# A change to a kernel

A Trainium2 kernel in raw Bass. Each change is traced through the code before it is run; then its result is given, and at the end why.

## The inputs

From the reference program:

~~~python
D_MODEL = 1024
BATCH = 1
SEQ = 256
DEPTH = 2
SC_WIDTH = D_MODEL // 2
SC_KERNEL = 3
MLA_HEADS = 8
MLA_NOPE = 64
MLA_ROPE = 32
MLA_V = 64
MLA_Q_RANK = 384
MLA_KV_RANK = 256
ROPE_BASE = 10000.0
Q_BLOCK = 128
IN_COLS = 3 * SC_WIDTH + MLA_Q_RANK + MLA_KV_RANK + MLA_ROPE
MIX_WIDTH = SC_WIDTH + MLA_HEADS * MLA_V
CONF_KERNEL = 31
CONF_WIDTH = D_MODEL
D_FF = 4 * D_MODEL
N_EVEN = (DEPTH + 1) // 2
N_ODD = DEPTH // 2
EPS = 1e-6
DEPTH_2 = 1
HEAD_DIM = 64
ROPE_THETA = 10000.0
NORM_EPS = 1e-6
NEG_INF = -1e30
DIFF_HEADS = 4
DIFF_V_DIM = 2 * HEAD_DIM
DIFF_WIDTH = DIFF_HEADS * DIFF_V_DIM
NSA_HEADS = 8
NSA_KV_GROUPS = 2
NSA_HEADS_PER_GROUP = NSA_HEADS // NSA_KV_GROUPS
NSA_WIDTH = NSA_HEADS * HEAD_DIM
KV_COLS = NSA_KV_GROUPS * HEAD_DIM
CMP_BLOCK = 32
CMP_STRIDE = 16
CMP_HIDDEN = 4 * HEAD_DIM
SLC_BLOCK = 64
SLC_TOPK = 16
WINDOW = 512
NSA_Q_BLOCK = 64
N_BRANCHES = 3
MIX_WIDTH_2 = DIFF_WIDTH + NSA_WIDTH
_drawn_inputs = setup_inputs
def setup_inputs(seed=0):
    out = dict(first_inputs(seed))
    for name, value in second_inputs(seed + 1).items():
        if name != "x":
            out[name + "_2"] = value
    return out
def setup_inputs(seed=0):
    import zlib
    import numpy as np
    out = dict(_drawn_inputs(seed))
    spreads = {}
    factors = {'even_q_norm': 8.0,
     'even_kv_norm': 7.534,
     'odd_b_pw1': 3.904,
     'odd_ln_b': 4.138,
     'lambda_q1_2': 200.0,
     'lambda_q2_2': 8.0,
     'lambda_k2_2': 8.0,
     'diff_subln_2': 3.244,
     'k_cmp_pos_2': 64.0,
     'v_cmp_pos_2': 4.585,
     'ffn_post_norm_2': 3.014,
     'lambda_k1_2': 8.0,
     'k_cmp_w1_2': 5.223,
     'k_cmp_w2_2': 5.025}
    for name, (base, spread) in spreads.items():
        noise = np.random.default_rng([zlib.crc32(name.encode()), seed]).standard_normal(out[name].shape)
        drawn = base * np.exp(spread * noise) if base else spread * noise
        out[name] = jnp.asarray(drawn.astype(out[name].dtype))
    for name, factor in factors.items():
        out[name] = (out[name] * factor).astype(out[name].dtype)
    return out
~~~

## The kernel

This version passes the check below. Parts that the changes do not touch are left out, as marked.

~~~python
from contextlib import ExitStack
import numpy as np
import concourse.bass as bass
from concourse import mybir
F32 = mybir.dt.float32
F32R = mybir.dt.float32r
BF16 = mybir.dt.bfloat16
I32 = mybir.dt.int32
ALU = mybir.AluOpType
ACT = mybir.ActivationFunctionType
AX = mybir.AxisListType.X
ds = bass.ds
P = 128
T = 256
M = T // P
D = 1024
KD = D // P
# ... lines 18 to 21 left out
NOPE, VD, NH = 64, 64, 8
QKD = NOPE + ROPE
A_COLS = QR + KVR + ROPE
MLP_BLOCKS = 4096 // 512
TAPS = 31
CONV_PAD = TAPS // 2
FFT = 128
VALID = FFT - TAPS + 1
# ... lines 30 to 32 left out
HD = 64
DH = 4
# ... lines 35 to 37 left out
PIECE = 2048
RING = 4
# ... lines 40 to 44 left out
C_WIN = 600
C_END = 632
# ... lines 47 to 74 left out
    half = np.arange(1, FFT // 2)
# ... lines 76 to 84 left out
        at = m * P + tok - (VALID * blk - CONV_PAD)
        inside = (at >= 0) & (at < FFT)
        c[:, C_FWD + i * P:C_FWD + (i + 1) * P] = np.where(inside[:, None], wave(is_sin, at), 0.0)
    both = np.arange(FFT) < FFT - 2
    for i, (m, blk) in enumerate(INV):
        at = m * P + tok - VALID * blk
# ... lines 91 to 105 left out
FIRST = {}
_n = 0
for _name, _count in STAGES:
    FIRST[_name] = _n
# ... lines 110 to 115 left out
        self.eng, self.sem, self.count, self.turn, self.per = eng, sem, 0, None, 0
    def link(self, ins):
        self.count += 1
        ins.then_inc(self.sem, 1)
        self.eng.wait_ge(self.sem, self.count if self.turn is None else self.turn * self.per + self.count)
    def enter(self, turn, per):
        self.turn, self.per, self.at = turn, per, self.count
# ... lines 123 to 125 left out
        self.turn = None
def two_blocks(nc, a, out):
    with ExitStack() as ctx:
# ... lines 129 to 131 left out
        def S(name):
            if name not in sems:
                sems[name] = ctx.enter_context(nc.semaphore(name))
            return sems[name]
        raw = [sb(f"raw{i}", [P, PIECE]) for i in range(RING)]
        w_hi = [sb(f"w_hi{i}", [P, PIECE], F32R) for i in range(RING)]
        w_lo = [sb(f"w_lo{i}", [P, PIECE], F32R) for i in range(RING)]
        x = sb("x_res", [P, M, D])
        act_hl = sb("act_hl", [P, KD, 2 * T], F32R)
        hl2 = sb("hl2", [P, 5, 2 * T], F32R)
        nrm = sb("nrm", [P, M, D])
        gain = [sb(f"gain{i}", [P, D]) for i in range(4)]
        cst = sb("cst", [P, C_END])
# ... lines 145 to 150 left out
        def AR(at, *dims, p=P, p0=0):
            n = int(np.prod(dims))
            v = arena[p0:p0 + p, at:at + n]
            if len(dims) == 2:
                return v.rearrange("p (a b) -> p a b", a=dims[0])
            if len(dims) == 3:
                return v.rearrange("p (a b c) -> p a b c", a=dims[0], b=dims[1])
            if len(dims) == 4:
                return v.rearrange("p (a b c d) -> p a b c d", a=dims[0], b=dims[1], c=dims[2])
            return v
# ... lines 161 to 186 left out
        bias_pw2, bias_dw = bias_rest[:, 0:512], bias_rest[:, 512:1024]
        sel = hl2[:, 4, 0:2 * P].rearrange("p (i t) -> p i t", i=2)
# ... lines 189 to 195 stand in the diff
        nqT = AR(5120, 4, T)
        kT2 = AR(6144, 4, 2, T)
        dv = AR(8192, M, 512)
        vsw = AR(9216, M, 2, 128)
        od = AR(9728, 8, P)
        t1, t2 = nrm[:, 0, :], nrm[:, 1, :]
        kcv = hl2[:, :, :].rearrange("p a b -> p (a b)")[:, 0:1088].rearrange("p (a i w) -> p a i w", a=2, i=2)
        vsel = nrm[:, 1, 0:512].rearrange("p (h d) -> p h d", h=8)
        pcT = nrm[:, 1, 512:768]
        pcm = nrm[:, 1, 768:1024].rearrange("p (m h n) -> p m h n", m=2, h=8)
        pc = nrm[:, 0, 0:256].rearrange("p (a h m n) -> p a h m n", a=2, h=4, m=2)
        hidrep = nrm[:, 0, 256:512].rearrange("p (c h n) -> p c h n", c=2, h=8)
        hid_kv = nrm[:, 0, 512:632]
        hidc, hidv = (hid_kv[:, 60 * i:60 * i + 60].rearrange("p (c n) -> p c n", c=2) for i in range(2))
        hid_th = nrm[:, 0, 640:760]
        hpre = nrm[0:67, 1, 512:1024].rearrange("p (a n) -> p a n", a=2)
        kcT = nrm[:, 0, 896:926]
        w2k = sb("w2k", [P, 2, 2, HD])
        w2v = sb("w2v", [P, 2, HD])
# ... lines 215 to 217 left out
        lamn = sb("lamn", [P, 1])
# ... lines 219 to 231 left out
        nmx = [st[:, 72 + 4 * i:76 + 4 * i] for i in range(2)]
        rsum = [st[:, 80 + 4 * i:84 + 4 * i] for i in range(2)]
        rinv = [st[:, 88 + 4 * i:92 + 4 * i] for i in range(2)]
        cf = [st[:, 96 + 4 * i:100 + 4 * i] for i in range(2)]
# ... lines 236 to 246 left out
        ps = ctx.enter_context(nc.psum_tensor("ps", [P, 8, 512], F32))
        ACC, UP = 0, 4
# ... lines 249 to 251 left out
        def tall_out(bank, m, width=1024):
            return ps[:, bank + 2 * m:bank + 2 * m + 2, :].rearrange("p b n -> p (b n)")[:, 0:width]
        def turned(bank, k0, n):
            v = ps[:, bank:bank + 4, :].rearrange("p b (h t) -> p (b h) t", h=2)
# ... lines 256 to 261 stand in the diff
            return ps[64 * par:64 * par + 64, ACC + 2:ACC + 4, :].rearrange("p a (i q) -> p a i q", q=2)[:, :, :, par]
        pos_cols = col[:, 0, VC["kpos"]:VC["kpos"] + 32].rearrange("p (a j) -> p a j", a=2)
# ... lines 264 to 272 left out
        w_in_2, w_out_2 = view_k(a["w_in_2"][0]), view_k(a["w_out_2"][0])
        cmp1 = [view_k(a["k_cmp_w1_2"][0]), view_k(a["v_cmp_w1_2"][0])]
        w_gate, w_up, w_down = view_k(a["w_gate_2"][0]), view_k(a["w_up_2"][0]), view_k(a["w_down_2"][0])
        piece = {}
# ... lines 277 to 289 left out
        for b in range(4):
            for h in range(2):
                piece[FIRST["pw1"] + 2 * b + h] = (4, 512, [
                    pw1[:, 4 * h:4 * h + 4, g, 256 * b:256 * b + 256] for g in range(2)])
# ... lines 294 to 300 stand in the diff
        def slot_of(n):
            return n % RING if n < FIRST["ffn"] else (n - FIRST["ffn"]) % FF_RING
# ... lines 303 to 318 left out
        with nc.Block() as block:
            @block.sync
            def _(sp):
                def load(n):
# ... lines 323 to 326 left out
                    for i, src in enumerate(srcs):
                        part = w // len(srcs)
                        sp.dma_start(dst[:, :, i * part:(i + 1) * part], src).then_inc(S(f"landed{slot_of(n)}"), 16)
# ... lines 330 to 437 left out
                def hi(n):
                    gp.wait_ge(S(f"landed{slot_of(n)}"), landed_at(n))
                    if n >= back(n):
                        gp.wait_ge(S("pe_piece"), n - back(n) + 1)
                    w = width_of(n)
                    gp.tensor_scalar(w_hi[slot_of(n)][:, 0:w], raw[slot_of(n)][:, 0:w], 1.0, 0.0,
                                     ALU.mult, ALU.add).then_inc(S("w_hi"), 1)
# ... lines 445 to 539 left out
            def _(dve):
# ... lines 541 to 549 left out
                def lo_until(n):
                    while cursor[0] <= min(n, N_PIECES - 1):
                        lo(cursor[0])
                        cursor[0] += 1
                def lo_half(n, half):
                    assert cursor[0] == n
                    w = width_of(n) // 2
                    c = slice(half * w, (half + 1) * w)
                    dve.wait_ge(S("w_hi"), n + 1)
                    ins = tt(w_lo[slot_of(n)][:, c], raw[slot_of(n)][:, c], w_hi[slot_of(n)][:, c].bitcast(F32),
                             ALU.subtract)
                    if half == 0:
                        link(ins)
                    else:
                        ins.then_inc(S("w_split"), 1)
                        cursor[0] = n + 1
                def piece_done(n, turn=0, per=0):
                    dve.wait_ge(S("pe_piece"), turn * per + n + 1)
                def act_lo(src, k0, n, count, scale=1.0):
                    dve.wait_ge(S("act_hi"), count)
                    dst, high = act_hl[:, k0:k0 + n, T:2 * T], act_hl[:, k0:k0 + n, 0:T].bitcast(F32)
                    if scale == 1.0:
                        tt(dst, src, high, ALU.subtract).then_inc(S("act_lo"), 1)
                    else:
                        stt(dst, src, scale, high, ALU.mult, ALU.subtract).then_inc(S("act_lo"), 1)
# ... lines 575 to 836 left out
                for j in range(5):
                    if j < 4:
                        dve.wait_ge(S("z_tanh"), j + 1)
                        c = slice(2 * j, 2 * j + 2)
                        stt(zb[:, c, :], eb[:, c, :], 1.0, zb[:, c, :], ALU.add, ALU.mult).then_inc(S("silu"), 1)
# ... lines 842 to 855 left out
                for m in range(M):
# ... lines 857 to 859 left out
                    link(tt(kd[:, m, 0:3, :, 1, :], ta, tb, ALU.add))
                dve.sem_inc(S("roped"), 1)
# ... lines 862 to 924 stand in the diff
                        gt = gates[:, :, 3 * h + 1:3 * h + 3]
                        link(tt(cf[b].rearrange("p (m a) -> p m a", m=2), rinv[b].rearrange("p (m a) -> p m a", m=2),
                                gt, ALU.mult))
                        for m, c in enumerate((slice(0, 128), slice(128, 384))):
                            for a_ in range(2):
                                ins = tsc(p2[b][:, a_, c], p2[b][:, a_, c], cf[b][:, 2 * m + a_:2 * m + a_ + 1], None,
                                          ALU.mult)
# ... lines 932 to 939 stand in the diff
                    dve.wait_ge(S("cscores"), 1)
# ... lines 941 to 947 stand in the diff
                    link(dve.tensor_reduce(cmx, pcv, AX, ALU.max))
                    tt(pcv, pcv, cmx.unsqueeze(2).to_broadcast([P, 16, 15]), ALU.subtract).then_inc(S("cshift"), 1)
                def compressed_weigh():
                    dve.wait_ge(S("cexp"), 1)
# ... lines 952 to 962 left out
                    for par in range(2):
# ... lines 964 to 991 stand in the diff
                    if t == DH + 3:
                        dve.tensor_reduce(ss8, sq, AX, ALU.add).then_inc(S("diff_ssq"), 1)
# ... lines 994 to 999 left out
                    if t >= DH + 4 and t % 2 == 0 and t <= HEADS:
                        pair = (t - DH) // 2 - 2
                        his[0] += 1
# ... lines 1003 to 1009 stand in the diff
                f0 = FIRST["ffn"]
                def silu_gate(i):
                    for j in range(2):
                        dve.wait_ge(S("ff_half"), 2 * i + j + 1)
                        dst = (gsum, usum)[j]
# ... lines 1015 to 1018 left out
                    tt(hb[:, 0:2, :], gsum, usum, ALU.mult).then_inc(S("ff_hidden"), 1)
# ... lines 1020 to 1047 left out
            def _(act):
# ... lines 1049 to 1056 left out
                def piece_done(n, turn=0, per=0):
                    act.wait_ge(S("pe_piece"), turn * per + n + 1)
# ... lines 1059 to 1061 left out
                def hi(n):
                    act.wait_ge(S(f"landed{slot_of(n)}"), landed_at(n))
                    act.wait_ge(S("pe_piece"), n - back(n) + 1)
                    act.wait_ge(S("w_hi"), n)
                    w = width_of(n)
                    f(w_hi[slot_of(n)][:, 0:w], raw[slot_of(n)][:, 0:w], ACT.Copy).then_inc(S("w_hi"), 1)
# ... lines 1068 to 1105 left out
                def high_of_turned(bank, pairs):
                    for j in range(pairs):
                        turns[0] += 1
                        act.wait_ge(S("turned"), turns[0])
                        act_high(turned(bank, 2 * j, 2), 2 * j, 2)
# ... lines 1111 to 1219 left out
                for b in range(4):
                    piece_done(FIRST["pw1"] + 2 * b + 1)
                    for m in range(M):
                        if b:
                            act.wait_ge(S("u"), 2 * b - 1 + m)
                        f(eg[:, m, :], ps[:, PW_BANKS[b][m], T:2 * T], ACT.Tanh, scale=0.5).then_inc(S("gate_tanh"), 1)
# ... lines 1226 to 1230 left out
                for k in range(KD):
                    act.wait_ge(S("turned"), turns[0] + k // 2 + 1)
                    f(zb[:, k, :], turned(UP, k, 1)[:, 0, :], ACT.Identity, bias=vcol("ln_b", k), scale=vcol("ln_g", k))\
                        .then_inc(S("z"), 1)
                    if k % 2:
                        act.wait_ge(S("z"), k + 1)
                        f(eb[:, k - 1:k + 1, :], zb[:, k - 1:k + 1, :], ACT.Tanh, scale=0.5).then_inc(S("z_tanh"), 1)
# ... lines 1238 to 1258 left out
                for j in range(2):
                    act.wait_ge(S("kd_turned"), j + 1)
                    f(kT2[:, 1 + j, :, :], ps[:, ACC + j, :].rearrange("p (g t) -> p g t", g=2), ACT.Copy)\
                        .then_inc(S("kT2"), 1)
                act.wait_ge(S("kd_turned"), 4)
                f(kcv[:, :, 0, 256:272], pos_cols, ACT.Copy)
# ... lines 1265 to 1307 stand in the diff
                    act.wait_ge(S("att_turned"), u + 1)
# ... lines 1309 to 1330 stand in the diff
                f0 = FIRST["ffn"]
                def gate_half(i, turn):
# ... lines 1333 to 1344 left out
                    f(esum, gsum, ACT.Tanh, scale=0.5).then_inc(S("ff_tanh"), 1)
                def ff_hi(i, dst=hl2):
                    act.wait_ge(S("ff_hidden"), i + 1)
                    f(dst[:, 0:2, 0:T], hb[:, 0:2, :], ACT.Copy, scale=0.5).then_inc(S("ff_hi"), 1)
# ... lines 1349 to 1360 left out
            def _(pe):
                def mm(o, l, r, start, stop):
                    return pe.matmul(o, l, r, start=start, stop=stop, skip_group_check=True)
                def turn(o, src):
                    return pe.transpose(o, src, ident[0:src.shape[0], 0:src.shape[0]])
                def arrived(n, turn_=0, per=0):
                    pe.wait_ge(S("w_split"), turn_ * per + n + 1)
                def pv_hl(tile, n):
                    return tile[slot_of(n)][:, :].rearrange("p (k n) -> p k n", k=4)
                def piece_of(tile, n):
                    return tile[slot_of(n)][:, :].rearrange("p (k n) -> p k n", k=8)
                def wide(n, bank, lhs_k0, moving, first, last, k, cols, turn_=0, per=0, read=None, out=False):
# ... lines 1373 to 1376 left out
                    for c in range(cols // P):
                        if read and c % 2 == 0:
                            pe.wait_ge(S(read[0]), read[1 + c // 2])
                        for kk in range(k):
# ... lines 1381 to 1383 left out
                            ins = mm(ps[:, bank + c, 0:width // 2], wl[:, kk, s], act_k[:, 0:width // 2],
                                     False, last and kk == k - 1)
# ... lines 1386 to 1392 stand in the diff
                    for kk in range(k):
                        for m in tiles:
                            h = lhs[:, lhs_k0 + kk, m * P:(m + 1) * P]
                            l = lhs[:, lhs_k0 + kk, T + m * P:T + (m + 1) * P]
                            for part, (lt, w) in enumerate(((h, wh), (h, wl), (l, wh))):
                                for j, c0 in enumerate(range(0, cols, 512)):
# ... lines 1399 to 1405 stand in the diff
                    return ins
                def tall_by_tile(n, lhs, first=False, waits=None, turn_bank=None):
# ... lines 1408 to 1412 left out
                    for h in range(2):
                        for j, (src, k0) in enumerate(lhs):
                            if h == 1 and j == len(lhs) - 1 and turn_bank is not None:
                                turn_m(turn_bank, 0)
                            ins = tall(n + j, ACC, src, k0, first and j == 0, j == len(lhs) - 1, 2, 1024, tiles=(1,),
                                       free=h == 1, half=h)
# ... lines 1419 to 1421 left out
                def turn_m(bank, m):
                    for k in range(KD):
# ... lines 1424 to 1427 left out
                        if k % 4 == 3:
                            ins.then_inc(S("turned"), 1)
                def wide_by_tile(n, turn_bank, between=None, out=False):
# ... lines 1431 to 1439 left out
                    for m in range(M):
                        if m == 1:
                            turn_m(turn_bank, 1)
                        for h in range(2):
                            need_lows(lows[0] + 2 * m + h + 1)
                            pe.wait_ge(S("w_hi"), n + h + 1)
# ... lines 1446 to 1671 left out
                tall_by_tile(FIRST["pw2"] + 1, [(act_hl, 2), (act_hl, 4), (act_hl, 6)],
                             waits=[("act_lo", lows[0] + j) for j in (2, 3, 4)], turn_bank=TURN_BANK[3])
# ... lines 1674 to 1684 left out
                for q in range(4):
                    if q == 3:
                        pe.wait_ge(S("roped"), 1)
                        pe.wait_ge(S("gate_e"), 1)
                        for j, kind in enumerate((1, 2, 0, 3)):
                            for g in range(2):
                                for m in range(M):
# ... lines 1692 to 1719 stand in the diff
                    for m in range(M):
# ... lines 1721 to 1742 stand in the diff
                        mm(ps[:, bank, c0:c0 + w], q[:, m * P:(m + 1) * P], key[:, 0:w], m == 0, False)
                    for m, (c0, w) in enumerate(spans):
                        ins = mm(ps[:, bank, c0 + w - P:c0 + w], mask_id[:, :], mask_neg[:, :], False, True)
                    return ins
                def turn_probs(bank, p):
                    turn(ps[:, bank, 0:128], p[:, 0:128])
                    turn(ps[:, bank, 128:256], p[:, 128:256])
                    return turn(ps[:, bank, 256:384], p[:, 256:384])
# ... lines 1751 to 1758 stand in the diff
                            q, key = dqkT[64 * j:64 * j + 64, u, :], dqkT[64 * j:64 * j + 64, 4 + u, :]
                        else:
# ... lines 1761 to 1797 stand in the diff
                        o = ps[r:r + 64, 6 + (h // 2) % 2, :]
# ... lines 1799 to 1803 left out
                    ins.then_inc(S("att_out"), 1)
                def compressed_kv():
# ... lines 1806 to 1852 stand in the diff
                lows[0] += 6
                tall_by_tile(FIRST["w_out_2"] + 1, [(act_hl, 2), (act_hl, 4), (act_hl, 6)],
                             waits=[None, ("act_lo", lows[0]), None], turn_bank=TURN_BANK[5])
                f0 = FIRST["ffn"]
                def gate_up(n, i, per):
                    free = ("ff_sum", 2 * i + 1, 2 * i + 2)
# ... lines 1859 to 1885 left out
~~~

## The check

Each version is built for the chip and then run in the instruction-level simulator with its race detector on. The run must end, and the outputs must be finite and agree with the reference within bounds. A version can fail by a data race, a semaphore race, a deadlock, NaN or inf, wrong values, a read of memory that it has not written, or a refusal by the build. The simulator fills memory that was never written with NaN and refuses most reads of bytes that still belong to an earlier tile. The race detector takes semaphore waits and drains, with what follows from them, as order. Queue order serves between TensorE's matmuls and transposes, except in the row-tile case below; on another engine it does not order a compute instruction's write after an earlier compute instruction's read, whatever the distance. It also counts as data races, when nothing orders them, two engines on one PSUM bank and 32-partition quadrant, reads included; two matmuls from different row tiles of one tiling mode into one bank and quadrant; and two Pool instructions in which different Q7 cores both read or both write the same 16 partitions, the cores being counted from each operand's start partition. A wait on an engine's compute instruction covers its earlier compute instructions. Most reads of SBUF or PSUM bytes last written under another tensor's name are refused, padding included.

## Change 1, to the kernel above

~~~diff
--- before.py
+++ after.py
@@ -189,7 +189,7 @@
         zb = AR(0, 8, T)
         eb = AR(7152, 8, T)
         tok2 = AR(0, 2048)
-        nqt = AR(2048, M, 8 * HD)
+        nqt = [AR(6144, 8 * HD), AR(7680, 8 * HD)]
         p2 = [AR(768 * i, 2, 384) for i in range(2)]
         pt2 = [AR(1536 + 768 * i, 2, 384) for i in range(2)]
         dqkT = AR(3072, 8, T)
@@ -256,6 +256,8 @@
             return v[:, k0:k0 + n, :]
         def turned_tile(bank, m, j):
             return ps[:, bank + 2 * m + j, :].rearrange("p (k t) -> p k t", k=4)
+        def score_bank(u):
+            return UP if u < DH else ACC + 2 - 2 * (u % 2)
         def kcv_of(par, part):
             return kcv[64 * par:64 * par + 64, :, part, 0:256]
         def turned_windows(par):
@@ -294,7 +296,8 @@
         W2C = [(2048, 792), (0, 1024), (1024, 1024)]
         for c, (n0, n) in enumerate(W2C):
             for j in range(4):
-                piece[FIRST["w_in_2"] + 4 * c + j] = (2, n, [w_in_2[:, 2 * j:2 * j + 2, n0:n0 + n]])
+                k0, kn, c0, cn = (4 * (j % 2), 4, n0 + 512 * (j // 2), 512) if c == 2 else (2 * j, 2, n0, n)
+                piece[FIRST["w_in_2"] + 4 * c + j] = (kn, cn, [w_in_2[:, k0:k0 + kn, c0:c0 + cn]])
         for a_ in range(2):
             for h in range(2):
                 piece[FIRST["cmp"] + 2 * a_ + h] = (8, 256, [cmp1[a_][:, 8 * h:8 * h + 8, :]])
@@ -862,63 +865,58 @@
                 lo_until(n + 7)
                 dve.wait_ge(S("gate_e"), 1)
                 link(tsc(gates[:, :, :], gates[:, :, :], 1.0, 0.5, ALU.add, ALU.mult))
-                lo_until(n + 10)
+                lo_until(n + 9)
                 dve.wait_ge(S("kcv_hi"), 1)
                 for par in range(2):
                     ins = tt(kcv_of(par, 1), turned_windows(par), kcv_of(par, 0).bitcast(F32), ALU.subtract)
                 tt(kcv[:, :, 1, 256:272], pos_cols, kcv[:, :, 0, 256:272].bitcast(F32), ALU.subtract)\
                     .then_inc(S("kcv_lo"), 1)
-                def rope_heads(bank, m, h0, heads, dst):
-                    src = tall_out(bank, m).rearrange("p (h d) -> p h d", d=HD)[:, h0:h0 + heads, :]
+                def rope_heads(src, m, heads, dst):
+                    src = src.rearrange("p (h d) -> p h d", d=HD)
                     ta, tb = (t[:, 0:heads * HD].rearrange("p (h d) -> p h d", d=HD) for t in (t1, t2))
                     link(rope(dst, src, tab(C_COS, m, heads), tab(C_SIN, m, heads), ta, tb, HD // 2))
-                lo_until(n + 11)
+                lo_until(n + 10)
+                link(dve.memset(hidrep, 0.0))
                 piece_done(n + 7)
                 dqk = tok2.rearrange("p (m h d) -> p m h d", m=2, h=16)
-                rope_heads(UP, 0, 0, 16, dqk[:, 0])
-                rope_heads(UP, 1, 0, 16, dqk[:, 1])
+                rope_heads(tall_out(UP, 0), 0, 16, dqk[:, 0])
+                rope_heads(tall_out(UP, 1), 1, 16, dqk[:, 1])
                 dve.sem_inc(S("roped"), 1)
-                for m in range(M):
-                    if m == 0:
-                        dve.wait_ge(S("dv_nq_tile"), 1)
-                    else:
-                        lo_until(n + 13)
-                        piece_done(n + 11)
-                    rope_heads(ACC, m, 8, 8, nqt[:, m, :].rearrange("p (h d) -> p h d", d=HD))
+                lo_until(n + 13)
+                def rope_queries_2(m):
+                    piece_done(n + 11)
+                    rope_heads(ps[:, ACC + 2 + m, :], m, 8, nqt[m].rearrange("p (h d) -> p h d", d=HD))
                     dve.sem_inc(S("nq_roped"), 1)
-                lo_until(FIRST["w_out_2"] - 1)
-                link(dve.memset(hidrep, 0.0))
-                dve.wait_ge(S("hid_tanh"), 1)
-                link(stt(hid_kv, hid_th, 1.0, ps[:, ACC + 3, 0:120], ALU.add, ALU.mult))
-                for c in range(2):
-                    ins = dve.tensor_copy(
-                        hidrep[:, c].rearrange("p (g r) n -> p g r n", g=2)[:, :, :, 0:15],
-                        hidv[:, c, :].rearrange("p (g n) -> p g n", g=2).unsqueeze(2).to_broadcast([P, 2, 4, 15]))
-                ins.then_inc(S("hidc"), 1)
+                def compressed_hidden():
+                    dve.wait_ge(S("hid_tanh"), 1)
+                    link(stt(hid_kv, hid_th, 1.0, ps[:, ACC + 1, 0:120], ALU.add, ALU.mult))
+                    for c in range(2):
+                        ins = dve.tensor_copy(
+                            hidrep[:, c].rearrange("p (g r) n -> p g r n", g=2)[:, :, :, 0:15],
+                            hidv[:, c, :].rearrange("p (g n) -> p g n", g=2).unsqueeze(2).to_broadcast([P, 2, 4, 15]))
+                    ins.then_inc(S("hidc"), 1)
                 HEADS = DH + NH
                 pcv = nrm[:, 0, 0:256].rearrange("p (r n) -> p r n", n=16)[:, :, 0:15]
                 sq = AR(3072, 8, P)
                 def row_max(u):
-                    b = u % 2
+                    b, bank = u % 2, score_bank(u)
                     dve.wait_ge(S("att_scores"), u + 1)
                     if u >= 2:
                         dve.wait_ge(S("att_exp"), u - 1)
-                    dve.tensor_reduce(nmx[b][:, 0:2], ps[:, 2 * b:2 * b + 2, 0:128], AX, ALU.max, negate=True)
-                    dve.tensor_reduce(nmx[b][:, 2:4], ps[:, 2 * b:2 * b + 2, 128:384], AX, ALU.max, negate=True)\
+                    dve.tensor_reduce(nmx[b][:, 0:2], ps[:, bank:bank + 2, 0:128], AX, ALU.max, negate=True)
+                    dve.tensor_reduce(nmx[b][:, 2:4], ps[:, bank:bank + 2, 128:384], AX, ALU.max, negate=True)\
                         .then_inc(S("att_max"), 1)
                 def weigh(u):
                     b = u % 2
                     dve.wait_ge(S("att_exp"), u + 1)
+                    if 2 <= u < DH + 2:
+                        dve.wait_ge(S("od"), u - 1)
                     link(dve.reciprocal(rinv[b], rsum[b]))
                     if u < DH:
-                        for m in range(M):
-                            ins = tt(cf[b][:, m:m + 1], rinv[b][:, 2 * m + 1:2 * m + 2], lamn[:, :], ALU.mult)
-                        link(ins)
+                        link(stt(cf[b][:, 0:2], rsum[b].rearrange("p (m a) -> p m a", m=2)[:, :, 0], lamn[:, :],
+                                 rinv[b].rearrange("p (m a) -> p m a", m=2)[:, :, 1], ALU.mult, ALU.mult))
                         for m, c in enumerate((slice(0, 128), slice(128, 384))):
-                            ins = tsc(p2[b][:, 1, c], p2[b][:, 1, c], cf[b][:, m:m + 1], None, ALU.mult)
-                        link(ins)
-                        for m, c in enumerate((slice(0, 128), slice(128, 384))):
-                            ins = stt(p2[b][:, 0, c], p2[b][:, 0, c], rinv[b][:, 2 * m:2 * m + 1], p2[b][:, 1, c],
+                            ins = stt(p2[b][:, 0, c], p2[b][:, 1, c], cf[b][:, m:m + 1], p2[b][:, 0, c],
                                       ALU.mult, ALU.add)
                     else:
                         h = u - DH
@@ -932,8 +930,8 @@
                     ins.then_inc(S("att_probs"), 1)
                 def compressed_kv():
                     dve.wait_ge(S("cmp_kv"), 1)
-                    tsc(kcT, ps[:, UP + 2, 0:30], 0.5, None, ALU.mult).then_inc(S("kcT"), 1)
-                    stt(vsel, ps[:, UP + 3, 0:64].unsqueeze(1).to_broadcast([P, 8, 64]), 0.5,
+                    tsc(kcT, ps[:, ACC + 1, 128:158], 0.5, None, ALU.mult).then_inc(S("kcT"), 1)
+                    stt(vsel, ps[:, ACC + 1, 192:256].unsqueeze(1).to_broadcast([P, 8, 64]), 0.5,
                         cst[:, C_BLK:C_BLK + 8].unsqueeze(2).to_broadcast([P, 8, 64]), ALU.mult, ALU.mult)\
                         .then_inc(S("vsel"), 1)
                 def compressed_shift():
@@ -941,7 +939,7 @@
                     neg = cst[:, C_CNEG:C_CNEG + 32].rearrange("p (m n) -> p m n", m=2)[:, :, 0:15]
                     for par in range(2):
                         ins = tt(pc[:, par, :, :, 0:15],
-                                 ps[:, UP + 2 + par, 0:128].rearrange("p (h m n) -> p h m n", h=4, m=2)[:, :, :, 0:15],
+                                 ps[:, UP + par, 0:128].rearrange("p (h m n) -> p h m n", h=4, m=2)[:, :, :, 0:15],
                                  neg.unsqueeze(1).to_broadcast([P, 4, 2, 15]), ALU.add)
                     ins.then_inc(S("cscores_read"), 1)
                     dve.wait_ge(S("cscores_read"), 1)
@@ -964,28 +962,30 @@
                         ins = tt(pmv[:, par, :, :, 0:15], pc[:, par, :, :, 0:15],
                                  one.unsqueeze(1).to_broadcast([P, 4, 2, 15]), ALU.mult)
                     ins.then_inc(S("pcm"), 1)
-                def diff_out(u):
-                    dve.wait_ge(S("att_out"), u + 1)
-                    dve.tensor_copy(od[:, 2 * u:2 * u + 2, :], ps[:, 6 + u % 2, 0:256].rearrange("p (m e) -> p m e", m=2))\
-                        .then_inc(S("od"), 1)
-                for t in range(HEADS + 2):
-                    if t == DH + 1:
-                        dve.wait_ge(S("pcm_turned"), 1)
-                        dve.tensor_copy(pcT, ps[:, UP, 0:256]).then_inc(S("pcT"), 1)
-                    if 1 <= t <= HEADS:
+                for u in range(DH):
+                    row_max(u)
+                    lo_until(n + 14 + u if u < 3 else 0)
+                    if u == DH - 1:
+                        compressed_hidden()
+                    weigh(u)
+                    if u < 2:
+                        rope_queries_2(u)
+                row_max(DH)
+                compressed_kv()
+                weigh(DH)
+                row_max(DH + 1)
+                compressed_shift()
+                compressed_weigh()
+                for t in range(DH + 2, HEADS + 2):
+                    if t <= HEADS:
                         weigh(t - 1)
                     if t < HEADS:
                         row_max(t)
-                    if t == 0:
-                        compressed_kv()
-                    if t == 1:
-                        compressed_shift()
-                    if t == 2:
-                        compressed_weigh()
-                    if 2 <= t < 2 + DH:
-                        diff_out(t - 2)
-                    if 1 <= t <= 8:
-                        lo_half(FIRST["w_out_2"] + (t - 1) // 2, (t - 1) % 2)
+                    if t == DH + 2:
+                        dve.wait_ge(S("pcm_turned"), 1)
+                        dve.tensor_copy(pcT, ps[:, UP + 3, 0:256]).then_inc(S("pcT"), 1)
+                    if t < DH + 8:
+                        lo_half(n + 17 + (t - DH - 2) // 2, t % 2)
                     if t == DH + 2:
                         dve.wait_ge(S("od"), DH)
                         link(tt(sq, od, od, ALU.mult))
@@ -1003,7 +1003,7 @@
                         act_lo(ps[:, 6 + pair % 2, 0:T].unsqueeze(1), 4 + pair, 1, his[0])
                 for j in range(2):
                     his[0] += 1
-                    act_lo(turned(ACC, 2 * j, 2), 2 * j, 2, his[0])
+                    act_lo(turned(ACC + 2, 2 * j, 2), 2 * j, 2, his[0])
                 his[0] += 1
                 act_lo(ps[:, 7, 0:T].unsqueeze(1), 7, 1, his[0])
                 boundary(5, FIRST["ffn"] - 1)
@@ -1265,43 +1265,42 @@
                 for par in range(2):
                     ins = f(kcv_of(par, 0), turned_windows(par), ACT.Copy)
                 ins.then_inc(S("kcv_hi"), 1)
-                hi(n + 10)
-                hi(n + 11)
+                for k in range(10, 13):
+                    hi(n + k)
+                piece_done(n + 9)
                 for m in range(M):
-                    if m == 0:
-                        act.wait_ge(S("dv_nq_tile"), 1)
-                    else:
-                        piece_done(n + 11)
-                    f(dv[:, m, :], tall_out(ACC, m)[:, 0:512], ACT.Copy).then_inc(S("dv"), 1)
-                    hi(n + 12 + m)
-                for k in range(14, 18):
-                    hi(n + k)
-                for a_ in range(2):
-                    piece_done(FIRST["cmp"] + 2 * a_ + 1)
-                    f(hpre[:, a_, :], ps[0:67, ACC + 2 * a_, 0:256], ACT.Copy).then_inc(S("hpre"), 1)
-                    if a_ == 0:
-                        hi(n + 18)
-                act.wait_ge(S("hid_turned"), 1)
-                f(hid_th, ps[:, ACC + 3, 0:120], ACT.Tanh, scale=0.5).then_inc(S("hid_tanh"), 1)
+                    f(dv[:, m, :], ps[:, ACC + m, :], ACT.Copy).then_inc(S("dv"), 1)
+                hi(n + 13)
                 for j in range(4):
                     act.wait_ge(S("dqk_turned"), j + 1)
                     f(dqkT[:, 2 * j:2 * j + 2, :], ps[:, UP + j, :].rearrange("p (h t) -> p h t", h=2), ACT.Copy,
                       scale=HD ** -0.5 if j < 2 else 1.0).then_inc(S("dqkT"), 1)
-                hi(n + 19)
-                for j in range(2):
-                    act.wait_ge(S("nq_turned"), j + 1)
-                    f(nqT[:, 2 * j:2 * j + 2, :], ps[:, UP + j, :].rearrange("p (h t) -> p h t", h=2), ACT.Copy,
-                      scale=HD ** -0.5).then_inc(S("nqT"), 1)
+                hi(n + 14)
+                def hidden_out():
+                    for a_ in range(2):
+                        piece_done(FIRST["cmp"] + 2 * a_ + 1)
+                        f(hpre[:, a_, :], ps[0:67, ACC, 256 * a_:256 * a_ + 256], ACT.Copy).then_inc(S("hpre"), 1)
+                def queries_turned():
+                    for j in range(2):
+                        act.wait_ge(S("nq_turned"), j + 1)
+                        f(nqT[:, 2 * j:2 * j + 2, :], ps[:, ACC + 2 + j, :].rearrange("p (h t) -> p h t", h=2), ACT.Copy,
+                          scale=HD ** -0.5).then_inc(S("nqT"), 1)
+                def diff_out(u):
+                    act.wait_ge(S("att_out"), u + 1)
+                    for m in range(M):
+                        ins = f(od[:, 2 * u + m, :], ps[:, UP + 3, m * P:(m + 1) * P], ACT.Copy,
+                                scale=rinv[u % 2][:, 2 * m:2 * m + 1])
+                    ins.then_inc(S("od"), 1)
                 HEADS = DH + NH
                 def exponentials(u):
-                    b = u % 2
+                    b, bank = u % 2, score_bank(u)
                     act.wait_ge(S("att_max"), u + 1)
                     if u >= 2:
                         act.wait_ge(S("att_turned"), u - 1)
                     for m, c in enumerate((slice(0, 128), slice(128, 384))):
                         for j in range(2):
                             k = 2 * m + j
-                            ins = f(p2[b][:, j, c], ps[:, 2 * b + j, c], ACT.Exp, bias=nmx[b][:, k:k + 1],
+                            ins = f(p2[b][:, j, c], ps[:, bank + j, c], ACT.Exp, bias=nmx[b][:, k:k + 1],
                                     accum_out=rsum[b][:, k:k + 1])
                     ins.then_inc(S("att_exp"), 1)
                 def probs_turned(u):
@@ -1309,22 +1308,44 @@
                     if u >= 2:
                         act.wait_ge(S("att_out"), u - 1)
                     if u < DH:
-                        f(pt2[u % 2][:, 0, :], ps[:, 4 + u % 2, 0:384], ACT.Copy).then_inc(S("att_pT"), 1)
+                        f(pt2[u % 2][:, 0, :], ps[:, UP + 2, 0:384], ACT.Copy).then_inc(S("att_pT"), 1)
                     else:
                         f(pt2[u % 2], ps[:, 4:6, 0:384], ACT.Copy).then_inc(S("att_pT"), 1)
-                for t in range(HEADS + 1):
+                exponentials(0)
+                hi(n + 15)
+                probs_turned(0)
+                exponentials(1)
+                hi(n + 16)
+                diff_out(0)
+                probs_turned(1)
+                exponentials(2)
+                diff_out(1)
+                hidden_out()
+                probs_turned(2)
+                queries_turned()
+                exponentials(3)
+                diff_out(2)
+                act.wait_ge(S("hid_turned"), 1)
+                f(hid_th, ps[:, ACC + 1, 0:120], ACT.Tanh, scale=0.5).then_inc(S("hid_tanh"), 1)
+                probs_turned(3)
+                exponentials(DH)
+                diff_out(3)
+                exponentials(DH + 1)
+                act.wait_ge(S("cshift"), 1)
+                pcv = nrm[:, 0, 0:256].rearrange("p (r n) -> p r n", n=16)[:, :, 0:15]
+                f(pcv, pcv, ACT.Exp).then_inc(S("cexp"), 1)
+                probs_turned(DH)
+                hi(n + 17)
+                for t in range(DH + 2, HEADS + 1):
                     if t < HEADS:
                         exponentials(t)
-                    if t == 1:
-                        act.wait_ge(S("cshift"), 1)
-                        pcv = nrm[:, 0, 0:256].rearrange("p (r n) -> p r n", n=16)[:, :, 0:15]
-                        f(pcv, pcv, ACT.Exp).then_inc(S("cexp"), 1)
-                    if 1 <= t < HEADS:
                         probs_turned(t - 1)
+                    if t < DH + 4:
+                        hi(n + 16 + t - DH)
                     if t >= DH + 4 and t % 2 == 0:
                         pair = (t - DH) // 2 - 2
                         pair_out(DH + 2 * pair + 1, "att_out", 6 + pair % 2, 4 + pair)
-                high_of_turned(ACC, 2)
+                high_of_turned(ACC + 2, 2)
                 probs_turned(HEADS - 1)
                 pair_out(HEADS - 1, "att_out", 7, 7)
                 boundary(5, FIRST["ffn"] - 1)
@@ -1386,7 +1407,7 @@
                         if out and c == 1:
                             ins.then_inc(S("front_out"), 1)
                     ins.then_inc(S("pe_piece"), 1)
-                def tall(n, bank, lhs, lhs_k0, first, last, k, cols, turn_=0, per=0, tiles=range(M), free=True, half=None):
+                def tall(n, bank, lhs, lhs_k0, first, last, k, cols, turn_=0, per=0, tiles=range(M), free=True, half=None, apart=2):
                     arrived(n, turn_, per)
                     wh = w_hi[slot_of(n)][:, 0:k * cols].rearrange("p (k n) -> p k n", k=k)
                     wl = w_lo[slot_of(n)][:, 0:k * cols].rearrange("p (k n) -> p k n", k=k)
@@ -1399,7 +1420,7 @@
                                     if half is not None and j != half:
                                         continue
                                     c1 = min(cols, c0 + 512)
-                                    ins = mm(ps[:, bank + 2 * m + j, 0:c1 - c0], lt, w[:, kk, c0:c1],
+                                    ins = mm(ps[:, bank + apart * m + j, 0:c1 - c0], lt, w[:, kk, c0:c1],
                                              first and kk == 0 and part == 0, last and kk == k - 1 and part == 2)
                     if free:
                         ins.then_inc(S("pe_piece"), 1)
@@ -1692,28 +1713,9 @@
                                     ins = turn(ps[:, ACC + j, g * T + m * P:g * T + (m + 1) * P], kd[:, m, 2 * kind + g, :])
                             ins.then_inc(S("kd_turned"), 1)
                     tall(n + 4 + q, UP, act_hl, 2 * q, q == 0, q == 3, 2, 1024)
-                for m in range(M):
-                    if m == 0:
-                        pe.wait_ge(S("kT2"), 2)
-                    else:
-                        pe.wait_ge(S("kcv_lo"), 1)
-                    for j in range(4):
-                        ins = tall(n + 8 + j, ACC, act_hl, 2 * j, j == 0, j == 3, 2, 1024, tiles=(m,), free=m == 1)
-                    if m == 0:
-                        ins.then_inc(S("dv_nq_tile"), 1)
-                for a_ in range(2):
-                    pe.wait_ge(S("nq_roped"), a_ + 1)
-                    pe.wait_ge(S("dv"), a_ + 1)
-                    for h in range(2):
-                        n = FIRST["cmp"] + 2 * a_ + h
-                        arrived(n)
-                        for kk in range(8):
-                            at = 8 * h + kk
-                            win = kcv[:, a_].rearrange("p i w -> p (i w)")[:, at:at + 529:8]
-                            mm(ps[0:67, ACC + 2 * a_, 0:256], win, piece_of(w_hi, n)[:, kk, :], at == 0, False)
-                            ins = mm(ps[0:33, ACC + 2 * a_, 0:256], win[:, 0:33], piece_of(w_lo, n)[:, kk, :],
-                                     False, at == 15)
-                        ins.then_inc(S("pe_piece"), 1)
+                pe.wait_ge(S("kT2"), 2)
+                for h in range(2):
+                    tall(n + 8 + h, ACC, act_hl, 4 * h, h == 0, h == 1, 4, 512, apart=1)
                 pe.wait_ge(S("roped"), 2)
                 tk = tok2.rearrange("p (m h d) -> p m h d", m=2, h=8)
                 for h in range(8):
@@ -1721,22 +1723,40 @@
                         ins = turn(ps[:, UP + h // 2, (h % 2) * T + m * P:(h % 2) * T + (m + 1) * P], tk[:, m, h, :])
                     if h % 2:
                         ins.then_inc(S("dqk_turned"), 1)
-                pe.wait_ge(S("hpre"), 2)
-                pe.wait_ge(S("nq_roped"), 2)
-                for a_ in range(2):
-                    for c in range(2):
-                        at = 60 * a_ + 30 * c
-                        ins = mm(ps[:, ACC + 3, at:at + 30], hpre[:, a_, c * P:(c + 1) * P],
-                                 cst[0:67, C_WIN:C_WIN + 30], True, True)
-                ins.then_inc(S("hid_turned"), 1)
-                for h in range(4):
-                    if h % 2 == 0:
-                        pe.wait_ge(S("dqkT"), h // 2 + 1)
-                    for m in range(M):
-                        ins = turn(ps[:, UP + h // 2, (h % 2) * T + m * P:(h % 2) * T + (m + 1) * P],
-                                   nqt[:, m, h * P:(h + 1) * P])
-                    if h % 2:
-                        ins.then_inc(S("nq_turned"), 1)
+                def query_block(h):
+                    if h == 0:
+                        pe.wait_ge(S("kcv_lo"), 1)
+                    tall(FIRST["w_in_2"] + 10 + h, ACC + 2, act_hl, 4 * h, h == 0, h == 1, 4, 512, apart=1)
+                def compress(q):
+                    a_, h = q // 2, q % 2
+                    n = FIRST["cmp"] + q
+                    if q == 0:
+                        pe.wait_ge(S("dv"), 1)
+                    arrived(n)
+                    for kk in range(8):
+                        at = 8 * h + kk
+                        win = kcv[:, a_].rearrange("p i w -> p (i w)")[:, at:at + 529:8]
+                        c = slice(256 * a_, 256 * a_ + 256)
+                        mm(ps[0:67, ACC, c], win, piece_of(w_hi, n)[:, kk, :], at == 0, False)
+                        ins = mm(ps[0:33, ACC, c], win[:, 0:33], piece_of(w_lo, n)[:, kk, :], False, at == 15)
+                    ins.then_inc(S("pe_piece"), 1)
+                def turn_hidden():
+                    pe.wait_ge(S("hpre"), 2)
+                    pe.wait_ge(S("dv"), 2)
+                    for a_ in range(2):
+                        for c in range(2):
+                            at = 60 * a_ + 30 * c
+                            ins = mm(ps[:, ACC + 1, at:at + 30], hpre[:, a_, c * P:(c + 1) * P],
+                                     cst[0:67, C_WIN:C_WIN + 30], True, True)
+                    ins.then_inc(S("hid_turned"), 1)
+                def turn_queries():
+                    pe.wait_ge(S("nq_roped"), 2)
+                    for h in range(4):
+                        for m in range(M):
+                            ins = turn(ps[:, ACC + 2 + h // 2, (h % 2) * T + m * P:(h % 2) * T + (m + 1) * P],
+                                       nqt[m][:, h * P:(h + 1) * P])
+                        if h % 2:
+                            ins.then_inc(S("nq_turned"), 1)
                 spans = ((0, 128), (128, 256))
                 def causal_scores(bank, q, key):
                     for m, (c0, w) in enumerate(spans):
@@ -1751,8 +1771,15 @@
                 def scores_of(u):
                     if u == 0:
                         pe.wait_ge(S("mask"), 1)
-                        pe.wait_ge(S("dqkT"), 4)
-                    if u >= 2:
+                        pe.wait_ge(S("dqkT"), 3)
+                    elif u < DH:
+                        pe.wait_ge(S("att_exp"), u)
+                    elif u == DH:
+                        pe.wait_ge(S("nqT"), 2)
+                        pe.wait_ge(S("hpre"), 2)
+                    elif u == DH + 1:
+                        pe.wait_ge(S("vsel"), 1)
+                    else:
                         pe.wait_ge(S("att_exp"), u - 1)
                     for j in range(2):
                         if u < DH:
@@ -1761,37 +1788,37 @@
                             h = u - DH
                             r = 64 * (h % 2)
                             q, key = nqT[r:r + 64, h // 2, :], kT2[r:r + 64, 1 + j, h // 4, :]
-                        ins = causal_scores(2 * (u % 2) + j, q, key)
+                        ins = causal_scores(score_bank(u) + j, q, key)
                     ins.then_inc(S("att_scores"), 1)
                 def turn_of(u):
                     pe.wait_ge(S("att_probs"), u + 1)
                     if u < DH:
-                        if u >= 2:
-                            pe.wait_ge(S("att_pT"), u - 1)
-                        ins = turn_probs(4 + u % 2, p2[u % 2][:, 0, :])
+                        pe.wait_ge(S("dqkT"), 4)
+                        if u:
+                            pe.wait_ge(S("att_pT"), u)
+                        ins = turn_probs(UP + 2, p2[u % 2][:, 0, :])
                     else:
-                        pe.wait_ge(S("att_pT"), u)
                         if u == DH:
-                            pe.wait_ge(S("pcT"), 1)
+                            pe.wait_ge(S("cscores_read"), 1)
+                        else:
+                            pe.wait_ge(S("att_pT"), u)
                         for j in range(2):
                             ins = turn_probs(4 + j, p2[u % 2][:, j, :])
                     ins.then_inc(S("att_turned"), 1)
                 def out_of(u):
                     pe.wait_ge(S("att_pT"), u + 1)
                     if u < DH:
-                        if u == 0:
-                            pe.wait_ge(S("cscores_read"), 1)
-                        if u >= 2:
-                            pe.wait_ge(S("od"), u - 1)
+                        if u:
+                            pe.wait_ge(S("od"), u)
                         pt = pt2[u % 2][:, 0, :]
-                        o = ps[:, 6 + u % 2, :]
+                        o = ps[:, UP + 3, :]
                         mm(o[:, 0:128], pt[:, 0:128], dv[:, 0, u * P:(u + 1) * P], True, True)
                         mm(o[:, 128:256], pt[:, 128:256], dv[:, 0, u * P:(u + 1) * P], True, False)
                         ins = mm(o[:, 128:256], pt[:, 256:384], dv[:, 1, u * P:(u + 1) * P], False, True)
                     else:
                         h = u - DH
-                        if h in (0, 2):
-                            pe.wait_ge(S("od"), 3 + h // 2)
+                        if h == 0:
+                            pe.wait_ge(S("pcT"), 1)
                         if h % 2 == 0 and h >= 4:
                             need_lows(lows[0] + h // 2 - 1)
                         r, g = 64 * (h % 2), h // 4
@@ -1806,47 +1833,71 @@
                     pe.wait_ge(S("hidc"), 1)
                     pe.wait_ge(S("small"), 16 * 12)
                     for c in range(2):
-                        mm(ps[:, UP + 2, 0:30], w2k[:, c, :, :].rearrange("p u d -> p (u d)"), hidc[:, c, :],
+                        mm(ps[:, ACC + 1, 128:158], w2k[:, c, :, :].rearrange("p u d -> p (u d)"), hidc[:, c, :],
                            c == 0, c == 1)
                     for c in range(2):
-                        ins = mm(ps[:, UP + 3, 0:64], hidrep[:, c].rearrange("p h n -> p (h n)"), w2v[:, c, :],
+                        ins = mm(ps[:, ACC + 1, 192:256], hidrep[:, c].rearrange("p h n -> p (h n)"), w2v[:, c, :],
                                  c == 0, c == 1)
                     ins.then_inc(S("cmp_kv"), 1)
                 def compressed_scores():
                     pe.wait_ge(S("kcT"), 1)
                     pe.wait_ge(S("vsel"), 1)
-                    pe.wait_ge(S("nqT"), 2)
+                    pe.wait_ge(S("att_exp"), DH)
                     for h in range(NH):
                         r, g = 64 * (h % 2), h // 4
                         for m in range(M):
                             c = (h // 2) * 32 + m * 16
-                            ins = mm(ps[:, UP + 2 + h % 2, c:c + 15], nqT[r:r + 64, h // 2, m * P:(m + 1) * P],
+                            ins = mm(ps[:, UP + h % 2, c:c + 15], nqT[r:r + 64, h // 2, m * P:(m + 1) * P],
                                      kcT[r:r + 64, 15 * g:15 * g + 15], True, True)
                     ins.then_inc(S("cscores"), 1)
-                for t in range(DH + NH + 1):
+                def turn_compressed():
+                    pe.wait_ge(S("pcm"), 1)
+                    pe.wait_ge(S("od"), DH)
+                    for m in range(M):
+                        ins = turn(ps[:, UP + 3, m * P:(m + 1) * P], pcm[:, m].rearrange("p h n -> p (h n)"))
+                    ins.then_inc(S("pcm_turned"), 1)
+                query_block(0)
+                scores_of(0)
+                query_block(1)
+                scores_of(1)
+                turn_of(0)
+                compress(0)
+                out_of(0)
+                compress(1)
+                scores_of(2)
+                turn_of(1)
+                compress(2)
+                out_of(1)
+                compress(3)
+                scores_of(3)
+                turn_of(2)
+                turn_queries()
+                out_of(2)
+                turn_hidden()
+                scores_of(DH)
+                turn_of(3)
+                compressed_kv()
+                out_of(3)
+                scores_of(DH + 1)
+                compressed_scores()
+                turn_of(DH)
+                for t in range(DH + 2, DH + NH + 1):
                     if t < DH + NH:
                         scores_of(t)
-                    if t == 0:
-                        compressed_kv()
-                    if t == 1:
-                        compressed_scores()
+                    if t == DH + 2:
+                        turn_of(t - 1)
+                        turn_compressed()
                     if t == DH + NH:
                         pe.wait_ge(S("o_normed"), 1)
                         pe.wait_ge(S("att_exp"), t - 1)
                         for h in range(DH):
                             for m in range(M):
-                                ins = turn(turned(ACC, h, 1)[:, 0, m * P:(m + 1) * P], od[:, 2 * h + m, :])
+                                ins = turn(turned(ACC + 2, h, 1)[:, 0, m * P:(m + 1) * P], od[:, 2 * h + m, :])
                             if h % 2:
                                 ins.then_inc(S("turned"), 1)
-                    if t >= 2:
-                        out_of(t - 2)
-                    if t >= 1:
+                    out_of(t - 2)
+                    if t > DH + 2:
                         turn_of(t - 1)
-                    if t == DH:
-                        pe.wait_ge(S("pcm"), 1)
-                        for m in range(M):
-                            ins = turn(ps[:, UP, m * P:(m + 1) * P], pcm[:, m].rearrange("p h n -> p (h n)"))
-                        ins.then_inc(S("pcm_turned"), 1)
                 need_lows(lows[0] + 5)
                 tall(FIRST["w_out_2"], ACC, act_hl, 0, True, False, 2, 1024)
                 out_of(DH + NH - 1)
~~~

### Trace

1. Hunks in order.
- `nqt` becomes two arena views, 6144..6655 and 7680..8191.
- `score_bank(u)`: 4 for u<4, then 2 for even u, 0 for odd u.
- `w_in_2` pieces n+8..n+11 become (4, 512); n = FIRST["w_in_2"], so cmp is n+12..n+15 and w_out_2 starts at n+16.
- DVE: `lo_until` moved, `rope_queries_2` on banks 2 and 3, `compressed_hidden` on bank 1, new `weigh`, `diff_out` removed, new head order.
- ACT: `hi` order, `dv` from banks 0 and 1, `hidden_out` bank 0, `queries_turned` banks 2 and 3, `diff_out` bank 7, hand-written order.
- PE: `tall(apart=)`, `query_block`, `compress`, `turn_hidden`, `turn_queries`, `turn_compressed`, new waits in `scores_of`, `turn_of`, `out_of`.

2. Arena. `kT2 = AR(6144, 4, 2, T)`: kind k occupies 6144+512k. `nqt[0]` is kind 0 and `nqt[1]` is kind 3. The printed writes are `kT2[:, 1 + j]`, and the reads are `1 + j`, so kinds 1 and 2 (6656..7679) stay clear of both. `eb` (7152..9199) belongs to the earlier silu stage. `p2` and `pt2` overlay `tok2`; `exponentials(0)` follows `att_scores`, issued after the dqk transposes on PE. Closed.

3. Do the DVE and PE orders form a cycle? RING is 4, so `hi(k)` waits `pe_piece` k-3.
- PE: tall n+8, n+9, transposes, `query_block(0)` (n+10), `scores_of(0)`, `query_block(1)` (n+11), `scores_of(1)`, `turn_of(0)`, `compress(0)` (n+12).
- DVE `lo_until(n + 13)` needs `hi(n + 13)`, which waits for piece n+9. Met early.
- u=0: `lo_until(n + 14)` needs `hi(n + 14)`, needing n+10, before scores 0. Met.
- u=1: `hi(n + 15)` needs n+11, done before `turn_of(0)`. It sits before `probs_turned(0)` on ACT; `weigh(0)` needs only lo n+14. Met.
- u=2: `hi(n + 16)` needs `compress(0)`, which needs `dv` 1 and lo n+12. Met.
- `hidden_out` waits n+13 and n+15; `compress(3)` follows `out_of(1)`, which needs `od` 1 and `att_pT` 2, both earlier on ACT.
- `scores_of(3)` needs `att_exp` 3, issued before `hidden_out`.
- `weigh(2)` waits `od` 1, `weigh(3)` waits `od` 2: `diff_out(0)` and `diff_out(1)` come early enough.
- `compressed_hidden` waits `hid_tanh`, which needs `turn_hidden` after `out_of(2)`. ACT: `exponentials(3)` needs `row_max(3)`, issued before. `diff_out(2)` needs `out_of(2)`. Met.
- `weigh(4)` waits `od` 3; `weigh(5)` waits `od` 4, from `diff_out(3)` after `exponentials(4)`. `row_max(4)` precedes both.
- `scores_of(5)` waits `vsel`, from DVE `compressed_kv` after `row_max(4)`; PE `compressed_kv` needs `hidc`. Met.
- `lo_half` for t=6..11: pieces n+17, n+17, n+18, n+18, n+19, n+19; the cursor is n+17 after u=2. `hi(n + 16 + t - DH)` gives n+18, n+19.
No cycle appears in the printed lines.

4. Banks 0 and 1. Tall n+8, n+9 write them after `pe.wait_ge(S("kT2"), 2)`. ACT `dv` copies follow `piece_done(n + 9)`. `compress(0)` waits `dv` 1 for bank 0; `turn_hidden` waits `dv` 2 for bank 1. `compress(0..3)` all write bank 0: columns 0:256 for a_=0, 256:512 for a_=1, partitions 0:67.

The question: does ACT read bank 0 while PE still writes it? In `hidden_out`, a_=0 does `piece_done(FIRST["cmp"] + 1)`, that is n+13 (`compress(1)`), then reads `ps[0:67, ACC, 0:256]`. PE `compress(2)` and `compress(3)` write `ps[0:67, ACC, 256:512]`, the same bank and quadrants 0..2. The Trainium skill, PSUM — Partial Sum Buffer, states that different columns in one bank and quadrant still collide. So the order needs a chain.

What ACT has waited on before `hidden_out`: `exponentials(2)` (scores 2, before `compress(2)`), `probs_turned(1)` (`turn_of(1)`, before `compress(2)`), and `diff_out(1)`, which waits `att_out` 2. `out_of(1)` is issued after `compress(2)`, so `compress(2)` is covered. `compress(3)` is issued after `out_of(1)`. Its waits are `arrived(n+15)` only: `w_split` from the DVE lo at u=1, after `hi(n + 15)`, long before `hidden_out`. The `dv` wait applies to q=0 alone. No `hpre` wait stands before it.

So the a_=0 copy is ordered after `out_of(1)`, and `compress(3)` is also after `out_of(1)`, with nothing between the two. ACT's wait for n+15 comes only after the a_=0 read. The previous version used banks `ACC + 2 * a_`, 0 and 2, which kept them apart. This is an unordered PE write and ACT read on bank 0, on every schedule.

5. Accesses met earlier: is there a prior conflict?
- Banks 2, 3: `query_block(0)` waits `kcv_lo` 1, which follows `kcv_hi` and the DVE reads of `turned_windows`. `rope_queries_2` waits `piece_done(n + 11)`. `turn_queries` waits `nq_roped` 2.
- Banks 4, 5, scores 0: `dqkT` 3 covers the ACT copies of banks 4, 5, 6 and the key chunks 4, 5. Scores 1 waits `att_exp` 1, after `row_max(0)`. Scores 2 reads key chunk 6; `turn_of(0)` waited `dqkT` 4 earlier.
- Bank 6: `turn_of(0)` after `dqkT` 4; later turns wait `att_pT` u.
- Bank 7: `out_of(0)` follows `dqkT` 4; later ones wait `od` u.
- `rinv[0]`: read by `diff_out(0)`, rewritten in `weigh(2)` after `od` 1.
- `rsum[0]`: rewritten by `exponentials(2)` after `att_turned` 1, which follows `weigh(0)`.
- `link(dve.memset(hidrep, 0.0))` now runs before the ropes. `hidrep` is `nrm[:, 0, 256:512]`, inside `t1`. `rope_heads` with 16 heads passes `t1[:, 0:1024]` as scratch, with 8 heads `t1[:, 0:512]`. The padding column n=15 of `hidrep` may then hold rope scratch instead of zero. The body of `rope` is left out. That column feeds only rows of `vsel` with n=15, finite at worst; its effect depends on `pcm` padding lines that are left out. At most a later value fault.
- `hpre` is `nrm[0:67, 1, 512:1024]`; the 8-head ropes use `t2[:, 0:512]`, disjoint. The 16-head ropes precede it through `roped` 2 and the PE chain.

6. Later places. Bank 1: the tanh reads it after `hid_turned`; DVE reads after `hid_tanh`; PE `compressed_kv` waits `hidc`. Its two groups run one after the other, each opened with start. The two DVE reads end in `vsel`, which scores 5 waits on before writing banks 0 and 1. Scores 4 on banks 2, 3 waits `nqT` 2. `compressed_scores` waits `att_exp` 4 for banks 4, 5. `turn_compressed` waits `od` 4; `out_of(4)` waits `pcT`. In `weigh`, p0 + p1·(rsum0·lamn·rinv1), scaled by rinv0 in `diff_out`, equals the old expression. The finding in `compress` accumulation: the start at `at == 0` of a_=1 clears bits only after group a_=0 has ended, so the sums hold.

7. Weighing. No build refusal and no deadlock is seen. The first certain fault is step 4: ACT's read of bank 0 columns 0:256 against `compress(3)`'s matmuls into columns 256:512 of the same bank and quadrants, with no semaphore chain either way. The moved memset is a possible later value error and ranks below. The forecast is a data race reported as a PSUM bank conflict.

Verdict before the run: it fails with a data race (chance of passing: 4 in 100).

### Result

The version failed with a data race.

~~~text
PsumBankConflict: PSUM bank conflict (core 0): Activation READ(ps) and the earlier PE WRITE(ps) both use PSUM bank 0, partitions 0-31, and nothing orders them: the earlier instruction is PE instruction #3359 and engine Activation is only synchronized with PE instructions through #3343.
Prior Instruction I-5460 :  PE Matmult out=[dt.float32@ps_set+256:[[4096, 33], [1, 256]]] in=[dt.float32r@w_lo3_set+1792:[[2048, 128], [1, 256]], dt.float32r@hl2_set+559:[[2560, 128], [8, 33]]] start_tensor_calc=False stop_tensor_calc=True tile_size=(128, 64) tile_position=(0, 0)  update:S[pe_piece]++1
Current Instruction I-2418 : ACT Activation wait:S[pe_piece]>=106 out=[dt.float32@nrm_set+1536:[[2048, 67], [1, 256]]] in=[dt.float32@ps_set:[[4096, 67], [1, 256]], 0, 1, 0] func=ActivationFunctionType.Copy  update:S[hpre]++1
~~~

## Trying a fix

Step 4 found this: PE's pe_piece matmul is compress(3), into bank 0 columns 256:512; Activation's hpre copy, waiting for 106, reads columns 0:256. The first copy needs piece n+15, which the second already awaits. The hidrep memset, step 5's erased padding, moves behind the ropes.

~~~diff
--- before.py
+++ after.py
@@ -877,5 +877,4 @@
                     link(rope(dst, src, tab(C_COS, m, heads), tab(C_SIN, m, heads), ta, tb, HD // 2))
                 lo_until(n + 10)
-                link(dve.memset(hidrep, 0.0))
                 piece_done(n + 7)
                 dqk = tok2.rearrange("p (m h d) -> p m h d", m=2, h=16)
@@ -889,4 +888,5 @@
                     dve.sem_inc(S("nq_roped"), 1)
                 def compressed_hidden():
+                    link(dve.memset(hidrep, 0.0))
                     dve.wait_ge(S("hid_tanh"), 1)
                     link(stt(hid_kv, hid_th, 1.0, ps[:, ACC + 1, 0:120], ALU.add, ALU.mult))
@@ -1279,5 +1279,5 @@
                 def hidden_out():
                     for a_ in range(2):
-                        piece_done(FIRST["cmp"] + 2 * a_ + 1)
+                        piece_done(FIRST["cmp"] + 3)
                         f(hpre[:, a_, :], ps[0:67, ACC, 256 * a_:256 * a_ + 256], ACT.Copy).then_inc(S("hpre"), 1)
                 def queries_turned():
~~~

Both copies now follow every matmul of compress(0..3). No cycle is added: ACT already waited for the same piece before leaving hidden_out, and no PE wait asks for hpre 1 alone. The memset keeps its link count and runs after the last rope scratch write and before the broadcast copies. What remains is a later race that the first one hid, or wrong values resting on left-out lines. Chance of passing: 84 in 100.

The patched version passed the check.

The run confirms the `hpre` order: the patch cures the race, though the patched version was not run on a chip. It gives up the overlap of the first copy with `compress(3)`. The `hidrep` hunk was not tested alone and rests on a guess: the body of `rope` is left out, so "step 5's erased padding" states as fact what step 5 calls possible. The rest of the change stands.

## Why change 1 failed

The deciding rule stands in the Trainium skill, PSUM — Partial Sum Buffer: two engines on one bank and 32-partition quadrant collide even on disjoint columns. Before the change the groups used `ACC + 2 * a_`, banks 0 and 2, so the second never shared a bank with the first copy. A chip would be harmed if the accesses overlap: the same page reports a collision error and mostly wrong read data.

The trace in hindsight. Step 4 decided it and holds. Step 5's memset doubt rests on left-out lines (`rope`, the `pcm` padding). The patched version moves that line behind the printed ropes. Step 2's `eb` and `kT2` remarks also leaned on left-out waits and writes. Step 3's finding of no cycle is supported by the passing run, which keeps the same order of calls on each engine apart from the memset and waits for one piece earlier.

To carry over. When a change packs two matmul groups into different columns of one PSUM bank, check that each ScalarE or VectorE read of that bank and quadrant is ordered against every PE write to it, including the other group's later matmuls.
